# A change to a kernel

A Trainium2 kernel in Tile for eight cores. Each change is traced through the code before it is run; then its result is given, and at the end why.

## The inputs

From the reference program:

~~~python
D_MODEL = 1024
BATCH = 1
SEQ = 256
DEPTH = 2
CTX_LEN = 256
GRID_W = 64
DIFF_HEADS = 4
DIFF_HD = 64
DIFF_VD = 2 * DIFF_HD
MLA_HEADS = 8
MLA_NOPE = 64
MLA_ROPE = 32
MLA_VD = 64
MLA_Q_RANK = 384
MLA_KV_RANK = 256
FOURIER_GROUPS = 4
FOURIER_GROUP_DIM = 128
N_BRANCHES = 3
D_FF = 2816
Q_BLOCK = 128
ROPE_BASE = 10000.0
RMS_EPS = 1e-6
N_MOD = 9
DIFF_Q_W = DIFF_HEADS * 2 * DIFF_HD
DIFF_V_W = DIFF_HEADS * DIFF_VD
FOURIER_W = FOURIER_GROUPS * FOURIER_GROUP_DIM
MLA_OUT_W = MLA_HEADS * MLA_VD
IN_SIZES = (DIFF_Q_W, DIFF_Q_W, DIFF_V_W, MLA_Q_RANK, MLA_KV_RANK, MLA_ROPE, FOURIER_W, N_BRANCHES * D_MODEL)
IN_WIDTH = sum(IN_SIZES)
kernel_name = 'hybrid_diff_mla_fourier_macaron_dit'
_drawn_inputs = setup_float32
def setup_float32(seed: int = 0) -> dict:
    key = jax.random.key(0)
    ks = jax.random.split(key, 24)
    def nrm(k, shape, s):
        return jax.random.normal(k, shape, jnp.float32) * s
    def gain(k, shape):
        return 1.0 + 0.02 * jax.random.normal(k, shape, jnp.float32)
    return {
        'x': nrm(ks[0], (BATCH, SEQ, D_MODEL), 1.0),
        'c': nrm(ks[1], (BATCH, D_MODEL), 1.0),
        'ctx': nrm(ks[2], (BATCH, CTX_LEN, D_MODEL), 1.0),
        'c_ctx': nrm(ks[3], (D_MODEL,), 1.0),
        'ada_w': nrm(ks[4], (DEPTH, D_MODEL, N_MOD * D_MODEL), 0.5 * D_MODEL ** -0.5),
        'ada_b': nrm(ks[5], (DEPTH, N_MOD * D_MODEL), 0.02),
        'norm_g': gain(ks[6], (DEPTH, 3, D_MODEL)),
        'ffn_w_in': nrm(ks[7], (DEPTH, 2, D_MODEL, 2 * D_FF), D_MODEL ** -0.5),
        'ffn_w_out': nrm(ks[8], (DEPTH, 2, D_FF, D_MODEL), D_FF ** -0.5),
        'w_in': nrm(ks[9], (DEPTH, D_MODEL, IN_WIDTH), D_MODEL ** -0.5),
        'diff_lambda': nrm(ks[10], (DEPTH, 4, DIFF_HD), 0.1),
        'diff_subln_g': gain(ks[11], (DEPTH, DIFF_VD)),
        'mla_q_norm_g': gain(ks[12], (DEPTH, MLA_Q_RANK)),
        'mla_w_uq': nrm(ks[13], (DEPTH, MLA_Q_RANK, MLA_HEADS * (MLA_NOPE + MLA_ROPE)), MLA_Q_RANK ** -0.5),
        'mla_kv_norm_g': gain(ks[14], (DEPTH, MLA_KV_RANK)),
        'mla_w_ukv': nrm(ks[15], (DEPTH, MLA_KV_RANK, MLA_HEADS * (MLA_NOPE + MLA_VD)), MLA_KV_RANK ** -0.5),
        'w_branch_diff': nrm(ks[16], (DEPTH, DIFF_V_W, D_MODEL), DIFF_V_W ** -0.5),
        'w_branch_mla': nrm(ks[17], (DEPTH, MLA_OUT_W, D_MODEL), MLA_OUT_W ** -0.5),
        'w_branch_fourier': nrm(ks[18], (DEPTH, FOURIER_W, D_MODEL), FOURIER_W ** -0.5),
        'w_out': nrm(ks[19], (DEPTH, D_MODEL, D_MODEL), D_MODEL ** -0.5),
        'final_norm_g': gain(ks[20], (D_MODEL,)),
    }
def setup_float32(seed=0):
    import zlib
    import numpy as np
    out = dict(_drawn_inputs(seed))
    spreads = {}
    factors = {'norm_g': 6.937,
     'diff_lambda': 8.0,
     'diff_subln_g': 8.0,
     'mla_q_norm_g': 8.0,
     'mla_w_uq': 2.765,
     'mla_kv_norm_g': 8.0,
     'final_norm_g': 2.957}
    for name, (base, spread) in spreads.items():
        noise = np.random.default_rng([zlib.crc32(name.encode()), seed]).standard_normal(out[name].shape)
        drawn = base * np.exp(spread * noise) if base else spread * noise
        out[name] = __import__('jax').numpy.asarray(drawn.astype(out[name].dtype))
    for name, factor in factors.items():
        out[name] = (out[name] * factor).astype(out[name].dtype)
    return out
def setup_inputs():
    return {k: jnp.asarray(v).astype(jnp.bfloat16) for k, v in setup_float32(0).items()}
~~~

## The kernel

This version passes the check below. Parts that the changes do not touch are left out, as marked.

~~~python
import math
import numpy as np
import ml_dtypes
import concourse.bass as bass
from concourse import mybir
from concourse.kernels.custom_comms.mesh import (
    tile_mesh_allgather_device,
    tile_mesh_alltoall_device,
)
F32 = mybir.dt.float32
F16 = mybir.dt.float16
BF = mybir.dt.bfloat16
I32 = mybir.dt.int32
ACTF = mybir.ActivationFunctionType
ALU = mybir.AluOpType
AX = mybir.AxisListType
GROUPS = [list(range(8))]
CORES = ("core_a", "core_b", "hbm")
PAIRS = ("core_a", "core_b")
EPS = 1e-6
# ... lines 21 to 28 stand in the diff
        "w_branch_diff": (None, None, CORES),
        "w_branch_mla": (None, None, CORES),
        "w_branch_fourier": (None, None, CORES),
        "w_out": (None, CORES, None),
    }
def _tables():
    t = np.arange(256)
    row, col = (t // 64).astype(np.float64), (t % 64).astype(np.float64)
    def rope(dim):
        nf = dim // 4
        fr = 10000.0 ** (-np.arange(nf) / nf)
        ar, ac = row[:, None] * fr, col[:, None] * fr
        ang = np.concatenate([ar, ar, ac, ac], -1)
        return np.cos(ang).T, np.sin(ang).T
# ... lines 43 to 49 stand in the diff
            perm[m + 16, m] = -1.0
        else:
            perm[m - 16, m] = 1.0
    d = np.arange(128)
    a = 2 * np.pi * ((d[:, None] * d[None, :]) % 128) / 128
    cs = np.concatenate([np.cos(a), np.sin(a)], 1) / math.sqrt(128.0)
    b = 2 * np.pi * ((t[:, None] * t[None, :]) % 256) / 256
    dn = np.stack([np.cos(b), -np.sin(b)], 1) / 16.0
    dn = dn.reshape(2, 128, 2, 256).transpose(1, 0, 2, 3)
    return rd, rm, perm, cs, dn
def kernel(tc, ins, outs):
# ... lines 61 to 66 stand in the diff
    c_dn = nc.inline_tensor(np.ascontiguousarray(dn, dtype=np.float16), name="c_dn")
    c_idb = nc.inline_tensor(np.eye(128).astype(ml_dtypes.bfloat16), name="c_idb")
    c_idf = nc.inline_tensor(np.eye(128).astype(np.float32), name="c_idf")
    pid = nc.sync.partition_id()
    hp = pid // 2
    hf = pid % 2
    vhf = nc.vector.partition_id() % 2
    import contextlib
    with contextlib.ExitStack() as st:
        cst = st.enter_context(tc.sbuf_pool(name="cst", bufs=1))
        wp = st.enter_context(tc.sbuf_pool(name="wp", bufs=1))
        sb = st.enter_context(tc.sbuf_pool(name="sb", bufs=2))
        pp = st.enter_context(tc.psum_pool(name="pp", bufs=6))
        paced = []
        def wload(out, in_, window=3):
            d = nc.sync.dma_start(out=out, in_=in_)
            if len(paced) >= window:
                tc.add_manual_dep(d.ins, paced[-window].ins.name,
                                  mybir.DependencyInfo(mybir.DependencyClass.Sync, mybir.DependencyReason.DATA),
                                  reason="pace the weight loads")
            paced.append(d)
        cc = cst.tile([16, 128], BF, name="cc")
# ... lines 89 to 110 stand in the diff
        cdn = cst.tile([128, 2, 2, 128], F16, name="cdn")
        crk = cst.tile([128, 2, 256], F32, name="crk")
        crq = cst.tile([128, 2, 128], F32, name="crq")
# ... lines 114 to 126 stand in the diff
        W = {}
        def load_ada(l, i):
            t = wp.tile([128, 8, 384], BF, name=f"ada{l}{i}", tag="ada", bufs=3)
            src = ins["ada_w"][l].rearrange("(k p) n -> p k n", p=128)
            for k in range(0, 8, 2):
                wload(t[:, k:k + 2, :], src[:, k:k + 2, bass.ds(pid * 384 + 3072 * i, 384)])
            W["ada", l, i] = t
        def load_ffn(l, j):
            a = wp.tile([128, 8, 2, 352], BF, name=f"fi{l}{j}", tag="fi", bufs=2)
            b = wp.tile([128, 3, 1024], BF, name=f"fo{l}{j}", tag="fo", bufs=2)
            src = ins["ffn_w_in"][l][j].rearrange("(k p) (g n) -> p k g n", p=128, g=2)
            for kk in range(0, 8, 2):
                for g in range(2):
                    wload(a[:, kk:kk + 2, g, :], src[:, kk:kk + 2, g, bass.ds(pid * 352, 352)])
            so = ins["ffn_w_out"][l][j]
            for m in range(3):
                mw = min(128, 352 - 128 * m)
                wload(b[0:mw, m, :], so[128 * m:128 * m + mw, :])
            W["fi", l, j], W["fo", l, j] = a, b
        def load_attn(l):
            src = ins["w_in"][l].rearrange("(k p) n -> p k n", p=128)
# ... lines 148 to 160 stand in the diff
                for kk in range(0, 8, 4):
                    wload(w[:, kk:kk + 4], src[:, kk:kk + 4, bass.ds(hp * 128 + off, 128)])
                W[nm, l] = w
# ... lines 164 to 177 stand in the diff
                for kk in range(0, 8, 4):
                    wload(wg[:, b, kk:kk + 4], src[:, kk:kk + 4, bass.ds(pid * 128 + (2720 + 1024 * b), 128)])
            W["g", l] = wg
            wb = wp.tile([128, 3, 4, 128], BF, name=f"wb{l}", tag="wb")
            for b, nm in enumerate(("w_branch_diff", "w_branch_mla", "w_branch_fourier")):
                wload(wb[:, b], ins[nm][l].rearrange("(k p) n -> p k n", p=128))
# ... lines 184 to 197 stand in the diff
                nc.vector.scalar_tensor_tensor(a, in0=y, scalar=-0.5, in1=y, op0=ALU.mult, op1=ALU.mult)
                nc.vector.tensor_tensor(a, a, v, op=ALU.mult)
                nc.vector.scalar_tensor_tensor(y, in0=a, scalar=1.5, in1=y, op0=ALU.add, op1=ALU.mult)
# ... lines 201 to 208 stand in the diff
        nc.vector.tensor_scalar_mul(ths[:], ths[:], 0.5)
        hl = cst.tile([64, 128], F16, name="hl")
        nc.vector.memset(hl[:], 0.0)
        nc.vector.tensor_copy(hl[0:16, :], ths[:])
        nc.vector.tensor_tensor(hl[32:48, :], ths[:], hl[0:16, :], op=ALU.subtract)
        tps = tp(F16)
        nc.tensor.transpose(tps[:, 0:64], hl[:], id16[0:64, 0:64])
        scT = cst.tile([128, 8, 4], F16, name="scT")
        for h in range(2):
# ... lines 218 to 235 stand in the diff
            md[l] = cst.tile([128, 3, 3, 8, 2], F32, name=f"md{l}")
            gg[l] = cst.tile([128, 3, 8, 2], F32, name=f"gg{l}")
            gt[l] = cst.tile([128, 3, 8, 2], F32, name=f"gt{l}")
        def ada(l, grp):
            ng = len(grp)
            ps = mm()
            pv = ps[:, 0:12 * ng].rearrange("p (j s) -> p j s", s=4)
            for gi, i in enumerate(grp):
                aw = W["ada", l, i]
                for j in range(3):
                    for k in range(8):
                        nc.tensor.matmul(pv[:, 3 * gi + j, :], lhsT=aw[:, k, 128 * j:128 * j + 128], rhs=scT[:, k, :],
                                         start=k == 0, stop=k == 7)
            mo = sb.tile([128, 3 * ng, 2], F32, name=f"mo{ng}", bufs=1)
            nc.vector.tensor_copy(mo[:], pv[:, :, 0:2])
            nc.vector.tensor_tensor(mo[:], mo[:], pv[:, :, 2:4], op=ALU.add)
            ma = sb.tile([128, 8, 6 * ng], F32, name=f"ma{ng}", bufs=1)
            tile_mesh_allgather_device(tc, ma[:], mo[:].rearrange("p a b -> p (a b)"), "R p f -> S p R f",
                                       replica_groups=GROUPS, stream="m")
            mav = ma[:].rearrange("p r (g j s) -> p g r j s", g=ng, s=2)
            for gi, i in enumerate(grp):
                m = md[l][:, i]
                nc.vector.tensor_tensor(
                    m.rearrange("p m n s -> p (m n) s").rearrange("p (r j) s -> p r j s", j=3), mav[:, gi],
                    prmT[:, l, 24 * i:24 * i + 24].rearrange("p (r j) -> p r j", j=3).unsqueeze(3).to_broadcast([128, 8, 3, 2]),
                    op=ALU.add)
                nc.vector.scalar_tensor_tensor(
                    gg[l][:, i], in0=m[:, 1], scalar=1.0,
                    in1=prmT[:, 2, 24 * l + 8 * i:24 * l + 8 * i + 8].unsqueeze(2).to_broadcast([128, 8, 2]),
                    op0=ALU.add, op1=ALU.mult)
                nc.vector.tensor_scalar_mul(gt[l][:, i], m[:, 2], 0.5 if i == 1 else 0.5 * HS)
                for si, z in enumerate("xc"):
                    M[l, i, z] = (gg[l][:, i, :, si], m[:, 0, :, si], gt[l][:, i, :, si])
        def rms_own(s, G, S, out):
            x = xo[s]
            sq = sb.tile([128, 8, 32], BF, name="sq" + s, bufs=1)
# ... lines 272 to 286 left out
        def norm_gather(s, l, i):
            G, S, _ = M[l, i, s]
            h = sb.tile([128, 8, 32], F16, name="h" + s, bufs=1)
            rms_own(s, G, S, h[:])
            hT = sb.tile([128, 8, 8, 32], F16, name="hT" + s, bufs=1)
# ... lines 292 to 294 left out
        def scatter(s, gate, mmf):
            part = sb.tile([128, 8, 8, 32], F16, name="pt" + s, bufs=1)
            for n in range(8):
                ps = mm()
                mmf(n, ps[:, 0:256])
                src = ps[:, 0:256].rearrange("p (r t) -> p r t", t=32)
# ... lines 301 to 304 left out
            rv = sb.tile([128, 8, 256], F16, name="rv" + s, bufs=1)
# ... lines 306 to 313 left out
        def ffn_in(s, l, j, hT):
            fi = W["fi", l, j]
            hid = sb.tile([128, 3, 256], F16, name="hid" + s, bufs=1)
            for m in range(3):
# ... lines 318 to 323 left out
                th = sb.tile([128, 256], F32, name="th")
# ... lines 325 to 338 left out
        def c_own(s, l, h):
            wc = W["wc", l]
# ... lines 341 to 349 left out
            sq = sb.tile([128, 5, 32], BF, name="csq" + s, bufs=1)
# ... lines 351 to 387 left out
        def kv_proj(s, l, hT, K):
            ps = mm()
            for k in range(8):
                nc.tensor.matmul(ps[:, 0:256], lhsT=W["k", l][:, k, :], rhs=hT[:, :, k, :], start=k == 0, stop=k == 7)
            kT = sb.tile([128, 256], F16, name="kT" + s, bufs=1)
            if s == "x":
                rope(ps[:, 0:256], crk, 256, kT[:])
            else:
                nc.scalar.activation(kT[:], ps[:, 0:256], ACTF.Copy)
            K["kT", s] = kT
            ps = mm()
            for k in range(8):
                nc.tensor.matmul(ps[:, 0:256], lhsT=W["v", l][:, k, :], rhs=hT[:, :, k, :], start=k == 0, stop=k == 7)
            v = token_major(ps, "v" + s)
            K["v", s] = v
        def token_major(ps, name):
            raw = sb.tile([128, 256], F16, name="vraw")
            nc.scalar.activation(raw[:], ps[:, 0:256], ACTF.Copy)
            t = tp(F16)
            for i in range(2):
                nc.tensor.transpose(t[:, 128 * i:128 * i + 128], raw[:, 128 * i:128 * i + 128], id16)
            v = sb.tile([128, 2, 128], F16, name=name, bufs=1)
            nc.vector.tensor_copy(v[:].rearrange("p a b -> p (a b)"), t[:, 0:256])
            return v
        def rope(ps, tab, n, out):
            raw = sb.tile([128, 256], F16, name="rraw")
            nc.scalar.activation(raw[:, 0:n], ps, ACTF.Copy)
            p2 = mm()
# ... lines 416 to 418 left out
            nc.vector.tensor_tensor(a[:, 0:n], ps, tab[:, 0, :], op=ALU.mult)
            nc.vector.tensor_tensor(b[:, 0:n], p2[:, 0:n], tab[:, 1, :], op=ALU.mult)
            nc.vector.tensor_tensor(out, a[:, 0:n], b[:, 0:n], op=ALU.add)
        def q_proj(s, l, hT, K):
            hs = sb.tile([128, 4, 8, 32], F16, name="hs", bufs=1)
            nc.vector.tensor_copy(hs[:], hT[:, bass.ds(vhf * 4, 4)])
            ps = mm()
            for k in range(8):
                nc.tensor.matmul(ps[:, 0:128], lhsT=W["q", l][:, k, :], rhs=hs[:, :, k, :], start=k == 0, stop=k == 7)
            qT = sb.tile([128, 128], F16, name="qT" + s, bufs=1)
# ... lines 429 to 435 stand in the diff
            for k in range(8):
                nc.tensor.matmul(ps[:, 0:256], lhsT=W["f", l][:, k, :], rhs=hT[:, :, k, :], start=k == 0, stop=k == 7)
            fT = sb.tile([128, 256], F16, name="fT")
            nc.scalar.activation(fT[:], ps[:, 0:256], ACTF.Copy)
            ps = mm()
            for t in range(2):
                nc.tensor.matmul(ps[:, 256 * t:256 * t + 256], lhsT=fT[:, 128 * t:128 * t + 128], rhs=cs16,
                                 start=True, stop=True)
            A = sb.tile([128, 2, 2, 128], F16, name="fA", bufs=1)
            nc.scalar.activation(A[:].rearrange("p a b c -> p (a b c)"), ps[:], ACTF.Copy)
            ps = mm()
# ... lines 447 to 449 left out
            nc.scalar.activation(yo[:, 2, :], ps[:, 0:128], ACTF.Copy)
        def gates(s, l, hT):
            g = sb.tile([128, 3, 256], F32, name="gt" + s, bufs=1)
            for b in range(3):
                ps = mm()
                for k in range(8):
                    nc.tensor.matmul(ps[:, 0:256], lhsT=W["g", l][:, b, k, :], rhs=hT[:, :, k, :], start=k == 0, stop=k == 7)
                nc.scalar.activation(g[:, b, :], ps[:, 0:256], ACTF.Tanh, scale=0.5)
            return g
        def mla_kv(s, l, cT, K):
            ukv = W["ukv", l]
            km = sb.tile([96, 2, 256], F16, name="km" + s, bufs=1)
            for h in range(2):
                ps = mm()
                for k in range(2):
                    nc.tensor.matmul(ps[0:64, 0:256], lhsT=ukv[:, k, h, 0, :], rhs=cT[:, :, 3 + k, :], start=k == 0, stop=k == 1)
                nc.scalar.activation(km[0:64, h, :], ps[0:64, 0:256], ACTF.Copy)
                nc.vector.tensor_copy(km[64:96, h, :].rearrange("p (r t) -> p r t", t=32), cT[64:96, :, 5, :])
            ps = mm()
            for k in range(2):
                nc.tensor.matmul(ps[:, 0:256], lhsT=W["uv", l][:, k].rearrange("p h d -> p (h d)"), rhs=cT[:, :, 3 + k, :],
                                 start=k == 0, stop=k == 1)
            vm = token_major(ps, "vm" + s)
            K["km", s], K["vm", s] = km, vm
        def mla_q(s, l, cT, K):
            ch = sb.tile([128, 4, 3, 32], F16, name="ch", bufs=1)
            nc.vector.tensor_copy(ch[:], cT[:, bass.ds(vhf * 4, 4), 0:3, :])
            qm = sb.tile([96, 2, 128], F16, name="qm" + s, bufs=1)
            for h in range(2):
                ps = mm()
# ... lines 480 to 537 stand in the diff
            nc.vector.tensor_copy(yo[:, 0:2, :].rearrange("p a b -> p (a b)"), tt[:, 0:256])
        def y_gather(s, yo):
            yT = sb.tile([128, 4, 2, 3, 128], F16, name="yT" + s, bufs=1)
            tile_mesh_allgather_device(tc, yT[:].rearrange("p a h b t -> p (a h) (b t)"), yo[:].rearrange("p b t -> p (b t)"),
                                       "R p f -> S p R f", replica_groups=GROUPS, stream=s)
            return yT
        def merge(s, l, yT, g):
            t = [sb.tile([128, 256], F32, name=f"mt{i}", bufs=1) for i in range(2)]
            mg = sb.tile([128, 256], F16, name="mg")
            for i, b in enumerate((2, 0, 1)):
                ps = mm()
                for k in range(4):
                    nc.tensor.matmul(ps[:, 0:256], lhsT=W["wb", l][:, b, k, :], rhs=yT[:, k, :, b, :], start=k == 0, stop=k == 3)
                z = t[0] if i == 0 else t[1]
                nc.vector.scalar_tensor_tensor(z[:], in0=g[:, b, :], scalar=1.0, in1=ps[:, 0:256], op0=ALU.add, op1=ALU.mult)
                if i:
                    nc.vector.tensor_tensor(mg[:] if i == 2 else t[0][:], t[0][:], t[1][:], op=ALU.add)
            def mmf(n, ps):
                nc.tensor.matmul(ps, lhsT=W["wo", l][:, 128 * n:128 * n + 128], rhs=mg[:], start=True, stop=True)
            return scatter(s, M[l, 1, s][2], mmf)
        H, R, K, C, Y, G, YT = {}, {}, {}, {}, {}, {}, {}
        def pre(s, l, i):
            H[s] = norm_gather(s, l, i)
        def ffn1(s, l, j, mid=None):
            hid = ffn_in(s, l, j, H[s][1])
            if mid:
                mid()
            R[s] = ffn_out(s, l, j, hid)
        def post(s, l, i):
            sum_in(s, R[s])
            pre(s, l, i)
        def kvq(s, l, q=True):
            kv_proj(s, l, H[s][1], K)
            if q:
                q_proj(s, l, H[s][1], K)
        def mla(s, l, q=True):
            mla_kv(s, l, C[s], K)
            if q:
                mla_q(s, l, C[s], K)
        def cown(s, l):
            C[s] = c_own(s, l, H[s][0])
        def four(s, l):
# ... lines 580 to 588 stand in the diff
        load_attn(0)
        load_ffn(0, 1)
        for i in range(3):
            load_ada(1, i)
# ... lines 593 to 598 stand in the diff
        ls = cst.tile([128, 4], F32, name="ls")
        nc.vector.tensor_reduce(ls[:], lt[:], axis=AX.X, op=ALU.add)
        nc.scalar.activation(ls[:], ls[:], ACTF.Exp)
        lam = cst.tile([128, 2], F32, name="lam")
        subs = cst.tile([128, 2, 128], F32, name="subs")
        for l in range(2):
            li = 0.8 - 0.6 * math.exp(-0.3 * l)
# ... lines 606 to 651 stand in the diff
        ffn1("x", 1, 1)
        sum_in("x", R["x"])
        fo = sb.tile([128, 8, 32], F32, name="fo", bufs=1)
        rms_own("x", prmT[:, 2, 48:56], None, fo[:])
        ob = sb.tile([32, 8, 128], BF, name="ob", bufs=1)
        for i in range(2):
            ps = mm()
            for n in range(4):
                nc.tensor.transpose(ps[0:32, 128 * n:128 * n + 128], fo[:, 4 * i + n, :], idf[:])
            nc.vector.tensor_copy(ob[:, 4 * i:4 * i + 4, :].rearrange("p a b -> p (a b)"), ps[0:32, :])
        og = wp.tile([32, 8, 1024], BF, name="og", tag="wc")
        tile_mesh_allgather_device(tc, og[:], ob[:].rearrange("p a b -> p (a b)"), "R p f -> S p R f",
                                   replica_groups=GROUPS, stream="x")
        nc.sync.dma_start(out=outs[0][0].rearrange("(r t) d -> t r d", t=32), in_=og[:])
~~~

## The check

Each version is built for the chip and then run in the instruction-level simulator with its race detector on. The run must end, and the outputs must be finite and agree with the reference within bounds. A version can fail by a data race, a semaphore race, a deadlock, NaN or inf, wrong values, a read of memory that it has not written, or a refusal by the build. The simulator fills memory that was never written with NaN and refuses most reads of bytes that still belong to an earlier tile. Tile gives a tile its slot at its first write; tiles of one tag take their slots in the order in which the code first writes them, while other ready work may be reordered; a deadlock over slots is found when the kernel is built.

## Change 1, to the kernel above

~~~diff
--- before.py
+++ after.py
@@ -21,8 +21,6 @@
 HS = 64.0
 def input_shard_spec():
     return {
-        "x": (None, CORES, None),
-        "ctx": (None, CORES, None),
         "ffn_w_out": (None, None, CORES, None),
         "mla_w_uq": (None, None, PAIRS),
         "mla_w_ukv": (None, None, PAIRS),
@@ -43,7 +41,7 @@
     cd, sd = rope(64)
     rd = np.stack([np.concatenate([cd, cd]), np.concatenate([sd, sd])], 1)
     cm, sm = rope(32)
-    rm = np.concatenate([cm, sm, cm, sm])
+    rm = np.concatenate([cm, sm, cm * 96 ** -0.5, sm * 96 ** -0.5])
     perm = np.zeros((128, 128))
     for m in range(128):
         if (m // 16) % 2 == 0:
@@ -61,6 +59,7 @@
     nc = tc.nc
     rd, rm, perm, cs, dn = _tables()
     c_rd = nc.inline_tensor(np.ascontiguousarray(rd, dtype=np.float32), name="c_rd")
+    c_rq = nc.inline_tensor(np.ascontiguousarray(rd * 0.125, dtype=np.float32), name="c_rq")
     c_rm = nc.inline_tensor(np.ascontiguousarray(rm, dtype=np.float32), name="c_rm")
     c_m16 = nc.inline_tensor(
         np.ascontiguousarray(np.concatenate([np.eye(128), perm, cs], 1), dtype=np.float16), name="c_m16")
@@ -89,22 +88,25 @@
         nc.sync.dma_start(out=cc[0:8, :], in_=ins["c"][0].rearrange("(a b) -> a b", b=128))
         nc.scalar.dma_start(out=cc[8:16, :], in_=ins["c_ctx"][:].rearrange("(a b) -> a b", b=128))
         m16 = cst.tile([128, 512], F16, name="m16")
-        nc.scalar.dma_start(out=m16[:], in_=c_m16[:])
         id16, perm16, cs16 = m16[:, 0:128], m16[:, 128:256], m16[:, 256:512]
+        nc.scalar.dma_start(out=id16, in_=c_m16[:, 0:128])
         idb = cst.tile([128, 128], BF, name="idb")
+        nc.scalar.dma_start(out=idb[:], in_=c_idb[:])
         xc = sb.tile([64, 1024], BF, name="xc", tag="xc", bufs=1)
         prm = sb.tile([72, 3, 128], BF, name="prm", tag="prm", bufs=1)
         nc.vector.memset(prm[:, 2, :], 0.0)
+        xt = {}
+        def load_tokens(s, nm):
+            xt[s] = sb.tile([128, 2, 1024], BF, name="xt" + s, tag="rv" + s, bufs=1)
+            nc.sync.dma_start(out=xt[s][:], in_=ins[nm][0].rearrange("(a p) d -> p a d", p=128))
         def small_loads():
-            nc.scalar.dma_start(out=idb[:], in_=c_idb[:])
-            nc.scalar.dma_start(out=prm[:, 0, :], in_=ins["ada_b"][0].rearrange("(a b) -> a b", b=128))
-            nc.scalar.dma_start(out=prm[0:48, 2, :], in_=ins["norm_g"][:].rearrange("l i (a b) -> (l i a) b", b=128))
-            nc.scalar.dma_start(out=xc[0:32, :], in_=ins["x"][0])
-            nc.scalar.dma_start(out=xc[32:64, :], in_=ins["ctx"][0])
-            nc.scalar.dma_start(out=prm[48:56, 2, :], in_=ins["final_norm_g"][:].rearrange("(a b) -> a b", b=128))
-            nc.scalar.dma_start(out=prm[56:62, 2, :], in_=ins["mla_q_norm_g"][:].rearrange("l (a b) -> (l a) b", b=128))
-            nc.scalar.dma_start(out=prm[62:66, 2, :], in_=ins["mla_kv_norm_g"][:].rearrange("l (a b) -> (l a) b", b=128))
-            nc.scalar.dma_start(out=prm[:, 1, :], in_=ins["ada_b"][1].rearrange("(a b) -> a b", b=128))
+            g = nc.gpsimd
+            g.dma_start(out=prm[:, 0, :], in_=ins["ada_b"][0].rearrange("(a b) -> a b", b=128))
+            g.dma_start(out=prm[0:48, 2, :], in_=ins["norm_g"][:].rearrange("l i (a b) -> (l i a) b", b=128))
+            g.dma_start(out=prm[48:56, 2, :], in_=ins["final_norm_g"][:].rearrange("(a b) -> a b", b=128))
+            g.dma_start(out=prm[56:62, 2, :], in_=ins["mla_q_norm_g"][:].rearrange("l (a b) -> (l a) b", b=128))
+            g.dma_start(out=prm[62:66, 2, :], in_=ins["mla_kv_norm_g"][:].rearrange("l (a b) -> (l a) b", b=128))
+            g.dma_start(out=prm[:, 1, :], in_=ins["ada_b"][1].rearrange("(a b) -> a b", b=128))
         sub = cst.tile([128, 2, 128], BF, name="sub")
         dl = sb.tile([128, 512], BF, name="dl", tag="mt1", bufs=1)
         idf = cst.tile([128, 128], F32, name="idf")
@@ -114,13 +116,16 @@
         cmk = cst.tile([64, 32], F32, name="cmk")
         cmq = cst.tile([128, 128], F32, name="cmq")
         def late_small_loads():
+            wload(xc[0:32, :], ins["x"][0][bass.ds(pid * 32, 32), :])
+            wload(xc[32:64, :], ins["ctx"][0][bass.ds(pid * 32, 32), :])
+            wload(m16[:, 128:512], c_m16[:, 128:512])
             for l in range(2):
                 wload(sub[:, l, :], ins["diff_subln_g"][l:l + 1, :].to_broadcast([128, 128]))
             wload(dl[:], ins["diff_lambda"][:].rearrange("l a d -> (l a d)").unsqueeze(0).to_broadcast([128, 512]))
             wload(cmk[:], c_rm[0:64, bass.ds(pid * 32, 32)])
             wload(cmq[64:128, :], c_rm[64:128, bass.ds(hf * 128, 128)])
             wload(crk[:], c_rd[:])
-            wload(crq[:], c_rd[:, :, bass.ds(hf * 128, 128)])
+            wload(crq[:], c_rq[:, :, bass.ds(hf * 128, 128)])
             for t in range(2):
                 wload(cdn[:, t], c_dn[:, t, :, bass.ds(hf * 128, 128)])
             wload(idf[:], c_idf[:])
@@ -148,13 +153,6 @@
             wc = wp.tile([128, 8, 704], BF, name=f"wc{l}", tag="wc")
             for kk in range(8):
                 wload(wc[:, kk, 0:672], src[:, kk, 1536:2208])
-            for a in range(2):
-                d0 = wc[:, :, 672 + 16 * a:680 + 16 * a]
-                d1 = wc[:, :, 680 + 16 * a:688 + 16 * a]
-                s0 = wc[:, :, 640 + 16 * a:648 + 16 * a]
-                s1 = wc[:, :, 648 + 16 * a:656 + 16 * a]
-                nc.vector.tensor_scalar_mul(d0, s1, -1.0)
-                nc.vector.tensor_copy(d1, s0)
             W["wc", l] = wc
             for nm, off in (("k", 512), ("v", 1024), ("q", 0), ("f", 2208)):
                 w = wp.tile([128, 8, 128], BF, name=f"w{nm}{l}", tag=f"w{nm}")
@@ -164,14 +162,10 @@
             ukv = wp.tile([128, 2, 2, 2, 64], BF, name=f"ukv{l}", tag="ukv")
             wload(ukv[:].rearrange("p k h v d -> p k (h v d)"), ins["mla_w_ukv"][l].rearrange("(k p) n -> p k n", p=128))
             uv = wp.tile([128, 2, 2, 64], BF, name=f"uv{l}", tag="uv")
-            nc.vector.tensor_copy(uv[:], ukv[:, :, :, 1, :])
             W["uv", l] = uv
             uq = wp.tile([128, 3, 2, 128], BF, name=f"uq{l}", tag="uq")
             for h in range(2):
                 wload(uq[:, :, h, 0:96], ins["mla_w_uq"][l][:, 96 * h:96 * h + 96].rearrange("(k p) n -> p k n", p=128))
-            for a in range(2):
-                nc.vector.tensor_scalar_mul(uq[:, :, :, 96 + 16 * a:104 + 16 * a], uq[:, :, :, 72 + 16 * a:80 + 16 * a], -1.0)
-                nc.vector.tensor_copy(uq[:, :, :, 104 + 16 * a:112 + 16 * a], uq[:, :, :, 64 + 16 * a:72 + 16 * a])
             W["ukv", l], W["uq", l] = ukv, uq
             wg = wp.tile([128, 3, 8, 128], BF, name=f"wg{l}", tag="wg")
             for b in range(3):
@@ -184,14 +178,29 @@
             wo = wp.tile([128, 1024], BF, name=f"wo{l}", tag="wo")
             wload(wo[:], ins["w_out"][l])
             W["wb", l], W["wo", l] = wb, wo
+        def prep_c(l):
+            wc = W["wc", l]
+            for a in range(2):
+                d0 = wc[:, :, 672 + 16 * a:680 + 16 * a]
+                d1 = wc[:, :, 680 + 16 * a:688 + 16 * a]
+                s0 = wc[:, :, 640 + 16 * a:648 + 16 * a]
+                s1 = wc[:, :, 648 + 16 * a:656 + 16 * a]
+                nc.vector.tensor_scalar_mul(d0, s1, -1.0)
+                nc.vector.tensor_copy(d1, s0)
+        def prep_u(l):
+            ukv, uv, uq = W["ukv", l], W["uv", l], W["uq", l]
+            nc.vector.tensor_copy(uv[:], ukv[:, :, :, 1, :])
+            for a in range(2):
+                nc.vector.tensor_scalar_mul(uq[:, :, :, 96 + 16 * a:104 + 16 * a], uq[:, :, :, 72 + 16 * a:80 + 16 * a], -1.0)
+                nc.vector.tensor_copy(uq[:, :, :, 104 + 16 * a:112 + 16 * a], uq[:, :, :, 64 + 16 * a:72 + 16 * a])
         def mm():
             return pp.tile([128, 512], F32, name="mm", tag="mm", bufs=6)
         def tp(dt):
             return pp.tile([128, 1024], dt, name="tp", tag="tp", bufs=2) if dt != F32 else mm()
         def newton(v, n, tag):
             P = v.shape[0]
-            y = sb.tile([128, n], F32, name="nwy" + tag)
-            a = sb.tile([128, n], F32, name="nwa" + tag)
+            y = sb.tile([128, n], F32, name="nwy" + tag, tag=f"nwy{n}")
+            a = sb.tile([128, n], F32, name="nwa" + tag, tag=f"nwa{n}", bufs=1)
             y, a = y[0:P, :], a[0:P, :]
             nc.vector.tensor_scalar(y.bitcast(I32), v.bitcast(I32), -0.5, float(0x5F3759DF), op0=ALU.mult, op1=ALU.add)
             for _ in range(2):
@@ -201,8 +210,10 @@
             return y
         onesb = cst.tile([128, 128], BF, name="onesb")
         nc.vector.memset(onesb[:], 1.0)
+        load_tokens("x", "x")
         load_ada(0, 0)
         small_loads()
+        load_tokens("c", "ctx")
         ths = cst.tile([16, 128], F32, name="ths")
         nc.scalar.activation(ths[:], cc[:], ACTF.Tanh, scale=0.5)
         nc.vector.scalar_tensor_tensor(ths[:], in0=ths[:], scalar=1.0, in1=cc[:], op0=ALU.add, op1=ALU.mult)
@@ -218,18 +229,46 @@
             nc.vector.tensor_copy(scT[:, :, 2 * h:2 * h + 2],
                                   tps[:, 32 * h:32 * h + 16].rearrange("p (s k) -> p k s", s=2))
         prmT = cst.tile([128, 3, 128], F32, name="prmT")
-        tps = tp(BF)
-        for i in range(3):
-            nc.tensor.transpose(tps[:, 128 * i:128 * i + 72], prm[:, i, :], idb[0:72, 0:72])
-        for i in range(3):
-            nc.vector.tensor_copy(prmT[:, i, 0:72], tps[:, 128 * i:128 * i + 72])
+        def params():
+            tps = tp(BF)
+            for i in range(3):
+                nc.tensor.transpose(tps[:, 128 * i:128 * i + 72], prm[:, i, :], idb[0:72, 0:72])
+            for i in range(3):
+                nc.vector.tensor_copy(prmT[:, i, 0:72], tps[:, 128 * i:128 * i + 72])
         xo = {}
-        tps = tp(BF)
-        for n in range(8):
-            nc.tensor.transpose(tps[:, 64 * n:64 * n + 64], xc[:, 128 * n:128 * n + 128], idb[0:64, 0:64])
-        for i, s in enumerate("xc"):
-            xo[s] = cst.tile([128, 8, 32], F32, name=f"xo{s}")
-            nc.vector.tensor_copy(xo[s][:], tps[:, 0:512].rearrange("p (n t) -> p n t", t=64)[:, :, 32 * i:32 * i + 32])
+        def own_tokens():
+            tps = tp(BF)
+            for n in range(8):
+                nc.tensor.transpose(tps[:, 64 * n:64 * n + 64], xc[:, 128 * n:128 * n + 128], idb[0:64, 0:64])
+            for i, s in enumerate("xc"):
+                xo[s] = cst.tile([128, 8, 32], F32, name=f"xo{s}")
+                nc.vector.tensor_copy(xo[s][:], tps[:, 0:512].rearrange("p (n t) -> p n t", t=64)[:, :, 32 * i:32 * i + 32])
+        def all_tokens(s):
+            xT = sb.tile([128, 8, 256], BF, name="xT" + s, tag="pt" + s, bufs=1)
+            sq = sb.tile([128, 8, 256], BF, name="xq" + s, tag="hT" + s, bufs=1)
+            ps = mm()
+            for i in range(2):
+                t = tp(BF)
+                for k in range(4):
+                    for a in range(2):
+                        nc.tensor.transpose(t[:, 256 * k + 128 * a:256 * k + 128 * a + 128],
+                                            xt[s][:, a, 128 * (4 * i + k):128 * (4 * i + k) + 128], idb[:])
+                nc.vector.tensor_copy(xT[:, 4 * i:4 * i + 4].rearrange("p k t -> p (k t)"), t[:])
+                nc.scalar.activation(sq[:, 4 * i:4 * i + 4].rearrange("p k t -> p (k t)"), t[:], ACTF.Square)
+            for k in range(8):
+                nc.tensor.matmul(ps[:, 0:256], lhsT=onesb[:], rhs=sq[:, k, :], start=k == 0, stop=k == 7)
+            v = sb.tile([128, 256], F32, name="th")
+            nc.vector.tensor_scalar(v[:], ps[:, 0:256], 1.0 / 1024, EPS, op0=ALU.mult, op1=ALU.add)
+            return xT, newton(v[:], 256, "x" + s)
+        def modulate_all(s, l, xT, r):
+            G, S, _ = M[l, 0, s]
+            hT = sb.tile([128, 8, 8, 32], F16, name="hT" + s, bufs=1)
+            for k in range(8):
+                t = sb.tile([128, 256], F32, name="mtmp", tag="th")
+                nc.vector.scalar_tensor_tensor(t[:], in0=xT[:, k, :], scalar=G[:, k:k + 1], in1=r, op0=ALU.mult, op1=ALU.mult)
+                nc.scalar.activation(hT[:, :, k, :], t[:].rearrange("p (r t) -> p r t", t=32), ACTF.Identity,
+                                     bias=S[:, k:k + 1])
+            return None, hT
         M = {}
         md, gg, gt = {}, {}, {}
         for l in range(2):
@@ -429,7 +468,7 @@
             if s == "x":
                 rope(ps[:, 0:128], crq, 128, qT[:])
             else:
-                nc.scalar.activation(qT[:], ps[:, 0:128], ACTF.Copy)
+                nc.scalar.activation(qT[:], ps[:, 0:128], ACTF.Copy, scale=0.125)
             K["qT", s] = qT
         def fourier(s, l, hT, yo):
             ps = mm()
@@ -480,58 +519,73 @@
                 for k in range(3):
                     nc.tensor.matmul(ps[:, 0:128], lhsT=W["uq", l][:, k, h, :], rhs=ch[:, :, k, :], start=k == 0, stop=k == 2)
                 if s == "x":
-                    nc.scalar.activation(qm[0:64, h, :], ps[0:64, 0:128], ACTF.Copy)
+                    nc.scalar.activation(qm[0:64, h, :], ps[0:64, 0:128], ACTF.Copy, scale=96 ** -0.5)
                     t = sb.tile([128, 128], F32, name="qr")
                     nc.vector.tensor_tensor(t[64:128, :], ps[64:128, 0:128], cmq[64:128, :], op=ALU.mult)
                     nc.vector.tensor_tensor(qm[64:96, h, :], t[64:96, :], t[96:128, :], op=ALU.add)
                 else:
-                    nc.scalar.activation(qm[:, h, :], ps[0:96, 0:128], ACTF.Copy)
+                    nc.scalar.activation(qm[:, h, :], ps[0:96, 0:128], ACTF.Copy, scale=96 ** -0.5)
             K["qm", s] = qm
-        def attend(q, ks, vs, scale, vd):
-            n = 256 * len(ks)
-            ps = mm()
-            for i, k in enumerate(ks):
-                nc.tensor.matmul(ps[:, 256 * i:256 * i + 256], lhsT=q, rhs=k, start=True, stop=True)
-            mx = sb.tile([128, 3], F32, name="mx", bufs=4)
-            nc.vector.reduce_max(mx[:, 0:1], ps[:, 0:n], axis=AX.X)
-            nc.vector.tensor_scalar_mul(mx[:, 0:1], mx[:, 0:1], -scale)
-            p = sb.tile([128, 512], F16, name="p")
-            nc.scalar.activation(p[:, 0:n], ps[:, 0:n], ACTF.Exp, scale=scale, bias=mx[:, 0:1], accum_out=mx[:, 1:2])
-            nc.vector.reciprocal(mx[:, 2:3], mx[:, 1:2])
-            t = tp(F16)
-            for i in range(n // 128):
-                nc.tensor.transpose(t[:, 128 * i:128 * i + 128], p[:, 128 * i:128 * i + 128], id16)
-            pT = sb.tile([128, 512], F16, name="pT")
-            nc.vector.tensor_copy(pT[:, 0:n], t[:, 0:n])
+        def att_scores(s, K):
+            src = ["c", "x"] if s == "x" else ["c"]
+            out = []
+            per = 2 // len(src)
+            for u in range(4):
+                if u % per == 0:
+                    ps = mm()
+                c0 = 64 * u
+                q = K["qT", s][c0:c0 + 64, :] if u < 2 else K["qm", s][:, u - 2, :]
+                o = 256 * (u % per)
+                for i, z in enumerate(src):
+                    k = K["kT", z][c0:c0 + 64, :] if u < 2 else K["km", z][:, u - 2, :]
+                    nc.tensor.matmul(ps[:, o + 256 * i:o + 256 * i + 256], lhsT=q, rhs=k, start=True, stop=True)
+                out.append(ps[:, o:o + 256 * len(src)])
+            return out
+        def att_softmax(s, S):
+            n = S[0].shape[-1]
+            mx = sb.tile([128, 4, 3], F32, name="mx" + s, bufs=1)
+            P = []
+            for u in range(4):
+                nc.vector.tensor_reduce(mx[:, u, 0:1], S[u], axis=AX.X, op=ALU.max, negate=True)
+                p = sb.tile([128, 512], F16, name="p", bufs=4)
+                nc.scalar.activation(p[:, 0:n], S[u], ACTF.Exp, bias=mx[:, u, 0:1], accum_out=mx[:, u, 1:2])
+                P.append(p)
+            return P, mx, n
+        def att_pv(s, l, K, sm, yo):
+            P, mx, n = sm
+            src = ["c", "x"] if s == "x" else ["c"]
+            nt = n // 128
             po = mm()
-            nt = n // 128
-            for i in range(nt):
-                nc.tensor.matmul(po[:, 0:vd], lhsT=pT[:, 128 * i:128 * i + 128], rhs=vs[i], start=i == 0, stop=i == nt - 1)
-            return po[:, 0:vd], mx[:, 2:3]
-        def attention(s, l, K, yo):
-            src = ["c", "x"] if s == "x" else ["c"]
-            o, r = [], []
-            for comp in range(2):
-                c0 = 64 * comp
-                a, b = attend(K["qT", s][c0:c0 + 64, :], [K["kT", z][c0:c0 + 64, :] for z in src],
-                              [K["v", z][:, t, :] for z in src for t in range(2)], 0.125, 128)
-                o.append(a)
-                r.append(b)
+            O = []
+            nc.vector.reciprocal(mx[:, :, 2:3], mx[:, :, 1:2])
+            for u in range(4):
+                t = tp(F16)
+                for i in range(nt):
+                    nc.tensor.transpose(t[:, 128 * i:128 * i + 128], P[u][:, 128 * i:128 * i + 128], id16)
+                pT = sb.tile([128, 512], F16, name="pT", bufs=3)
+                if u % 2:
+                    nc.scalar.activation(pT[:, 0:n], t[:, 0:n], ACTF.Copy)
+                else:
+                    nc.vector.tensor_copy(pT[:, 0:n], t[:, 0:n])
+                o = po[:, 128 * u:128 * u + 128] if u < 2 else po[:, 128 + 64 * u:192 + 64 * u]
+                for i in range(nt):
+                    z = src[i // 2]
+                    v = K["v", z][:, i % 2, :] if u < 2 else K["vm", z][:, i % 2, 64 * u - 128:64 * u - 64]
+                    nc.tensor.matmul(o, lhsT=pT[:, 128 * i:128 * i + 128], rhs=v, start=i == 0, stop=i == nt - 1)
+                O.append(o)
             rl = sb.tile([128, 4], F32, name="rl")
-            nc.vector.tensor_tensor(rl[:, 0:1], r[1], lam[:, l:l + 1], op=ALU.mult)
+            y = sb.tile([128, 2, 128], F16, name="ay")
+            nc.vector.tensor_tensor(rl[:, 0:1], mx[:, 1, 2:3], lam[:, l:l + 1], op=ALU.mult)
             t = sb.tile([128, 128], F32, name="at")
-            nc.vector.tensor_scalar_mul(t[:], o[1], rl[:, 0:1])
-            nc.vector.scalar_tensor_tensor(t[:], in0=o[0], scalar=r[0], in1=t[:], op0=ALU.mult, op1=ALU.subtract)
-            jk = sb.tile([128, 128], F32, name="jk")
+            nc.vector.tensor_scalar_mul(t[:], O[1], rl[:, 0:1])
+            nc.vector.scalar_tensor_tensor(t[:], in0=O[0], scalar=mx[:, 0, 2:3], in1=t[:], op0=ALU.mult, op1=ALU.subtract)
+            jk = sb.tile([128, 128], BF, name="jk", bufs=1)
             nc.scalar.activation(jk[:], t[:], ACTF.Square, accum_out=rl[:, 1:2])
+            for h in range(2):
+                nc.scalar.activation(y[:, 1, 64 * h:64 * h + 64], O[2 + h], ACTF.Copy, scale=mx[:, 2 + h, 2:3])
             nc.vector.tensor_scalar(rl[:, 2:3], rl[:, 1:2], 1.0 / 128, EPS, op0=ALU.mult, op1=ALU.add)
             rr = newton(rl[:, 2:3], 1, "a")
-            y = sb.tile([128, 2, 128], F16, name="ay")
             nc.vector.scalar_tensor_tensor(y[:, 0, :], in0=t[:], scalar=rr, in1=subs[:, l, :], op0=ALU.mult, op1=ALU.mult)
-            for h in range(2):
-                a, b = attend(K["qm", s][:, h, :], [K["km", z][:, h, :] for z in src],
-                              [K["vm", z][:, t, 64 * h:64 * h + 64] for z in src for t in range(2)], 96 ** -0.5, 64)
-                nc.vector.tensor_scalar_mul(y[:, 1, 64 * h:64 * h + 64], a, b)
             tt = tp(F16)
             for i in range(2):
                 nc.tensor.transpose(tt[:, 128 * i:128 * i + 128], y[:, i, :], id16)
@@ -580,9 +634,6 @@
             Y[s] = sb.tile([128, 3, 128], F16, name="yo" + s, bufs=1)
             fourier(s, l, H[s][1], Y[s])
         load_ffn(0, 0)
-        ada(0, [0])
-        pre("x", 0, 0)
-        pre("c", 0, 0)
         load_ada(0, 1)
         load_ada(0, 2)
         late_small_loads()
@@ -593,6 +644,20 @@
         load_ffn(1, 0)
         load_attn(1)
         load_ffn(1, 1)
+        tx = all_tokens("x")
+        params()
+        ada(0, [0])
+        H["x"] = modulate_all("x", 0, *tx)
+        tx = all_tokens("c")
+        ffn1("x", 0, 0)
+        H["c"] = modulate_all("c", 0, *tx)
+        own_tokens()
+        ada(0, [1, 2])
+        post("x", 0, 1)
+        prep_c(0)
+        cown("x", 0)
+        ffn1("c", 0, 0)
+        prep_u(0)
         lt = sb.tile([128, 4, 64], F32, name="lt", tag="mt0", bufs=1)
         dv = dl[:].rearrange("p (a b d) -> p a b d", b=2, d=64)
         nc.vector.tensor_tensor(lt[:], dv[:, :, 0, :], dv[:, :, 1, :], op=ALU.mult)
@@ -606,46 +671,47 @@
             nc.vector.tensor_tensor(lam[:, l:l + 1], ls[:, 2 * l:2 * l + 1], ls[:, 2 * l + 1:2 * l + 2], op=ALU.subtract)
             nc.vector.tensor_scalar_add(lam[:, l:l + 1], lam[:, l:l + 1], li)
             nc.vector.tensor_scalar_mul(subs[:, l, :], sub[:, l, :], 1.0 - li)
-        ffn1("x", 0, 0)
-        ada(0, [1, 2])
-        def mid():
-            post("x", 0, 1)
-        ffn1("c", 0, 0, mid)
-        cown("x", 0)
+        def att(s, l):
+            sm = att_softmax(s, att_scores(s, K))
+            att_pv(s, l, K, sm, Y[s])
+            YT[s] = y_gather(s, Y[s])
         kvq("x", 0)
         post("c", 0, 1)
+        cown("c", 0)
         mla("x", 0)
-        cown("c", 0)
         four("x", 0)
-        kvq("c", 0)
-        mla("c", 0)
+        G["x"] = gates("x", 0, H["x"][1])
+        kv_proj("c", 0, H["c"][1], K)
+        mla_kv("c", 0, C["c"], K)
+        att("x", 0)
+        q_proj("c", 0, H["c"][1], K)
+        mla_q("c", 0, C["c"], K)
         four("c", 0)
-        attention("c", 0, K, Y["c"])
-        YT["c"] = y_gather("c", Y["c"])
-        attention("x", 0, K, Y["x"])
-        YT["x"] = y_gather("x", Y["x"])
+        att("c", 0)
+        R["x"] = merge("x", 0, YT["x"], G["x"])
         G["c"] = gates("c", 0, H["c"][1])
-        G["x"] = gates("x", 0, H["x"][1])
+        post("x", 0, 2)
         R["c"] = merge("c", 0, YT["c"], G["c"])
         ada(1, [0, 1, 2])
-        R["x"] = merge("x", 0, YT["x"], G["x"])
+        ffn1("x", 0, 1)
         post("c", 0, 2)
-        ffn1("c", 0, 1, lambda: post("x", 0, 2))
-        ffn1("x", 0, 1, lambda: post("c", 1, 0))
-        ffn1("c", 1, 0, lambda: post("x", 1, 0))
-        def mid():
-            post("c", 1, 1)
-            cown("c", 1)
-        ffn1("x", 1, 0, mid)
-        kvq("c", 1, False)
+        post("x", 1, 0)
+        ffn1("c", 0, 1)
+        ffn1("x", 1, 0)
+        post("c", 1, 0)
         post("x", 1, 1)
-        mla("c", 1, False)
+        prep_c(1)
         cown("x", 1)
+        ffn1("c", 1, 0)
+        prep_u(1)
         kvq("x", 1)
+        post("c", 1, 1)
+        cown("c", 1)
         mla("x", 1)
         four("x", 1)
-        attention("x", 1, K, Y["x"])
-        YT["x"] = y_gather("x", Y["x"])
+        kvq("c", 1, False)
+        mla("c", 1, False)
+        att("x", 1)
         G["x"] = gates("x", 1, H["x"][1])
         R["x"] = merge("x", 1, YT["x"], G["x"])
         post("x", 1, 2)
~~~

### Trace

1. Hunks in order.
- Spec: `x` and `ctx` stop being sharded.
- `rm` rows 64-127 take `96 ** -0.5`; `c_rq` is new, `rd * 0.125`.
- `id16` and `idb` load early on the scalar queue; `m16[:, 128:512]` loads late.
- `load_tokens` fills `xt` under tags `rvx`, `rvc`; the small loads move to gpsimd.
- `late_small_loads` gains `xc` and the rest of `m16`; `crq` comes from `c_rq`.
- `load_attn` loses its vector work, which becomes `prep_c` and `prep_u`.
- `newton` tags go by width, `nwa` with one slot.
- `params`, `own_tokens`, `all_tokens`, `modulate_all` are new (tags `pt`, `hT`, `th`).
- q scaling moves into the q tiles.
- `attend` and `attention` become `att_scores`, `att_softmax`, `att_pv`.
- The driver is reordered.

2. Inputs. Does each core read its own tokens? `wload(xc[0:32, :], ins["x"][0][bass.ds(pid * 32, 32), :])` takes rows 32*pid to 32*pid+31 of 256; core 7 takes 224 to 255. `pid` is the sync engine's value and `wload` issues on sync. `xt` uses "(a p) d -> p a d", so slot a, partition p holds token 128a+p. Both match the unsharded shape.

3. Reused tags. `xt` is 2*1024*2 = 4096 bytes and `rv` is 8*256*2 = 4096. `xT` and `pt` are 4096 each, as are the squares and `hT`. Could an alias be overwritten early? `all_tokens("x")` reads `xt`; the first `rvx` write is in `scatter`, under `ffn1("x", 0, 0)`, after `modulate_all("x", ...)` has read `xT`. For c, `modulate_all("c", ...)` precedes `ffn1("c", 0, 0)`. The square tile's last reader is the ones matmul, ahead of the `hT` write. The code order serves every slot.

4. `all_tokens` indices. For i=0, k=0, a=0 the transpose goes to `t[:, 0:128]`; for k=3, a=1 to columns 896:1024. That is 1024 two-byte elements, 2048 bytes, one bank, in aligned even runs, so each transposed element lands at its own address. The feature block is 4i+k, up to 7. The sum uses eight matmuls into `ps[:, 0:256]`; `newton` returns about v^-0.5. `G[:, k:k+1]` and `S[:, k:k+1]` are F32 per-partition columns. Output `hT[:, :, k, :]` is [128,8,32], and the input splits as r*32+t. Values agree with norm, gain, shift.

5. `nwy256` has two slots; x's `y` is read by `modulate_all("x")` before c's is produced, and two could live together anyway. The callers in `rms_own` and `c_own` are in left-out lines; nothing can be settled there.

6. Names before reads. `params()` stands before `ada(0, [0])`, which reads `prmT`. `own_tokens()` stands before `post("x", 0, 1)`, the first `sum_in`. `prep_c(0)` is before `cown("x", 0)`; `prep_u(0)` before `mla("x", 0)`; `prep_c(1)` and `prep_u(1)` before their layer-1 readers. Thus `wc[..., 672:704]`, `uq[..., 96:128]` and `uv` are filled. `H["x"]` holds None in slot 0 only until `post` replaces it; `ffn1` reads slot 1.

7. Slot cycles with paced loads. Could a load early in the chain need something later in it? `ada10` waits for `ada(0, [0])`, needing only `ada00` and unpaced loads. `fi10` waits for `ffn1("c", 0, 0)`, which needs `fi00`. `wc1` waits for `cown("c", 0)`, needing `xc`, `wc0` and `ada02` or earlier. `wb1` waits for `merge("c", 0, ...)`; `fi11` for `ffn1("c", 0, 1)`, with `fi01` loaded earlier. `ada(1, ...)` reads loads ahead of `fi10`. No edge points backwards.

8. Scaling. For x, `crq` carries 0.125 on both sine and cosine; for c, `scale=0.125`. MLA x: rows 0:64 take 96^-0.5, and `cmq` rows 64:128 take it from `rm`; `cmk` reads rows 0:64, unscaled. `att_softmax` stores the negated max through `negate=True` and Exp uses scale 1. Each factor is applied once.

9. `att_scores`, s="x". `src` has two entries, `per = 2 // 2` = 1, so each u gets its own `mm()`: four of six banks. u=0 writes columns 0:256 and 256:512 from partitions 0:64 both times; u=1 does the same from 64:128 in another bank. One row position per bank.

10. `att_scores`, s="c". `src = ["c"]`, `per = 2`. u=0: `ps = mm()`, c0=0, o=0; operands `K["qT", s][0:64, :]` and `K["kT", z][0:64, :]`, output `ps[:, 0:256]`. u=1: 1 % 2 is nonzero, so `ps` is kept; c0=64, o=256; operands on partitions 64:128, output `ps[:, 256:512]`. The tile is 2048 bytes, one bank, all four quadrants. u=2 opens another bank, and u=2 and u=3 both start at partition 0 with 96 rows.

Is anything between the u=0 and u=1 matmuls? Operand partitions set the row tile: rows 0-63, then rows 64-127. The Trainium skill (TensorE: Matmul) has matmuls on distinct row groups run concurrently in the array, with starts about 4 ns apart. In-order completion does not keep their writes apart in time. The Trainium skill (PSUM) states that different row tiles may not access one bank at the same time, that software must synchronise them, and that two TensorE writes from different row tiles of one tiling mode into one bank and quadrant raise a collision.

11. Does some line order the pair? Both are TensorE instructions, so Tile leaves them only queue order, which is enough except across row tiles. The loop body contains only the matmul and `out.append`; no manual dependency, no second tile. `start=True` on both concerns the written bits: u=1 clears u=0's bits, but u=0 is a finished single-matmul group, so no value is lost that way. The removed `attend` called `ps = mm()` once per component, so rows 0-63 and 64-127 had separate banks. The new sharing removes that. The path is reached in `att("c", 0)`, with both operands ready since `q_proj("c", ...)`; nothing on TensorE need fall between the two.

12. `att_pv` briefly. `po` columns: 0:128, 128:256, 256:320, 320:384, all with 128 contracting rows, so one row tile; groups are finished in turn, so a later `start` loses no partial sum. `p` has four slots for four live tiles; `pT` has three. `mx[:, 2 + h, 2:3]` is an F32 scale column, written by the reciprocal first. The v slice at u=3 is 64:128. Nothing further is found.

13. Driver. `att("x", 0)` reads c's keys and values, made by `kv_proj("c", ...)` and `mla_kv("c", ...)` just above. `merge("x", ...)` follows `gates` and `att`. At layer 1, `kvq("c", 1, False)` and `mla("c", 1, False)` come before `att("x", 1)`.

14. Weighing. Loads, aliases, slots, scales and orders close. The one open fault is the c-stream score bank shared by row tiles 0 and 64 with only queue order between them: two unordered TensorE accesses to one PSUM bank, first met in `att("c", 0)`. The forecast is a report of a PSUM bank conflict there; the remaining doubt is whether the detector treats two matmuls of one queue as concurrent.

Verdict before the run: it fails with a data race (chance of passing: 32 in 100).

### Result

The version failed with a data race.

~~~text
concourse.bass_interp.WorkerRaceCondition: Worker process crashed during simulation: 1 (exit code 1), 2 (exit code 1), 3 (exit code 1), 4 (exit code 1), 5 (exit code 1), 6 (exit code 1), 7 (exit code 1), 8 (exit code 1)
Worker 1 raised bass_rust.PsumBankConflict: PSUM bank conflict (core 0): PE WRITE(mm_1453) and the earlier PE WRITE(mm_1453) both use PSUM bank 3, partitions 0-31, and nothing orders them: the earlier instruction is PE instruction #1178 and engine PE is only synchronized with PE instructions through #1168. PSUM collision: two Tensor Engine matmuls from different row tiles (stationary operands at SBUF partitions 0 and 64, tiling mode 64x128) write the same PSUM bank quadrant (partitions 0-127 and 0-127) without ordering. The PE array runs different row tiles of one tiling mode concurrently; on  [cut]
Prior Instruction I-1454 :  PE Matmult out=[dt.float32@mm_1453_set:[[512, 128], [1, 256]]] in=[dt.float16@kTc_1262_set:[[256, 64], [1, 256]], dt.float16@qTc_1415_set:[[128, 64], [1, 128]]] start_tensor_calc=True stop_tensor_calc=True tile_size=(64, 128) tile_position=(0, 0) ldweights=False  layer=timed_kernel
Current Instruction I-1455 :  PE Matmult out=[dt.float32@mm_1453_set+256:[[512, 128], [1, 256]]] in=[dt.float16@kTc_1262_set+16384:[[256, 64], [1, 256]], dt.float16@qTc_1415_set+8192:[[128, 64], [1, 128]]] start_tensor_calc=True stop_tensor_calc=True tile_size=(64, 128) tile_position=(64, 0) ldweights=False  update:S[PE_88]+=2 layer=timed_kernel
Prior Instruction Traceback:
File "kernel.py", line 690, in kernel
att("c", 0)
File "kernel.py", line 675, in att
sm = att_softmax(s, att_scores(s, K))
File "kernel.py", line 541, in att_scores
nc.tensor.matmul(ps[:, o + 256 * i:o + 256 * i + 256], lhsT=q, rhs=k, start=True, stop=True)
~~~

## Trying a fix

Steps 10 and 11 found it: `mm_1453` in bank 3 is the c-stream score tile, written by I-1454 at `tile_position=(0, 0)` and by I-1455 at `(64, 0)`, offset 256. The components need separate banks; u=2 and u=3 share one row position and may keep theirs.

~~~diff
--- before.py
+++ after.py
@@ -532,5 +532,5 @@
             per = 2 // len(src)
             for u in range(4):
-                if u % per == 0:
+                if u < 2 or u % per == 0:
                     ps = mm()
                 c0 = 64 * u
~~~

For c, u=0, u=1 and u=2 now each open a tile, and u=3 joins u=2's on the same row position. That is three score banks plus `po`, four of six; x keeps four plus `po`. u=1 still writes and reads columns 256:512, so the unwritten half is never read. The other printed pairs share no bank across row tiles. The doubt left is layer 1 and the values, which the first run never reached. Chance of passing: 80 in 100.

The patched version passed the check.

The run confirms that with `if u < 2 or u % per == 0:` the pair no longer meets in one bank and that no second fault shows, layer 1 and the values included; the patched version was not run on a chip. The patch cures the fault and adds no ordering. It gives up the shared bank for c's first two units: c takes three score banks instead of two. No other printed place needs mending.

## Why change 1 failed

The deciding rule stands in the message and in the Trainium skill's PSUM page: different row tiles of one tiling mode run concurrently, and software must order their writes to one bank and quadrant or keep them out of it. Before the change, `attend` took its own `ps = mm()` for each component, so the row tiles never met in one bank.

A run on the chip would fail too: that page reports error 1004 from four fp32 columns per matmul, and here there are 256.

The trace in hindsight. Steps 10 and 11 decided it and hold: the operands' partitions run out for "c", and the escape closed by showing that queue order alone stood between the two matmuls. The recounted numbers hold: 4096 bytes for the shared tags, `po` columns up to 384, 1024 elements in the transpose tile, four score banks for x. Step 5 stopped at left-out callers of `newton`. The doubt in step 14, whether the detector treats two matmuls of one queue as concurrent, is settled by the message: it does, across row tiles of one tiling mode. The patched version keeps the sharing of u=2 and u=3, which step 10 had placed on one row position, and it passes.

To carry over. When a change packs several matmul outputs into one PSUM tile, compare the start partitions of their operands: outputs from different row tiles of one tiling mode, such as 0 and 64 here, must not share a bank and quadrant without a synchronisation that orders their writes, since queue order alone does not separate them.
